# A change to a kernel

A Trainium2 kernel in raw Bass. Each change is traced through the code before it is run; then its result is given, and at the end why.

## The inputs

From the reference program:

~~~python
D_MODEL = 1024
BATCH = 1
SEQ = 512
DEPTH = 1
H_A = 8
DQK_A = D_MODEL // 16
DV_A = D_MODEL // 8
QK_A = H_A * DQK_A
V_A = H_A * DV_A
CHUNK = 64
CONV_K = 4
H_B = 8
HD_B = D_MODEL // 8
W_B = H_B * HD_B
QBLK = 128
D_FF = 4 * D_MODEL
EPS = 1e-6
IN_SIZES = (QK_A, QK_A, V_A, V_A, H_A, H_A, W_B, W_B, W_B, D_MODEL, D_MODEL)
IN_COLS = sum(IN_SIZES)
MLA_HEADS = 8
MLA_Q_RANK = 256
MLA_KV_RANK = 128
MLA_NOPE_DIM = 64
MLA_ROPE_DIM = 32
MLA_QK_DIM = MLA_NOPE_DIM + MLA_ROPE_DIM
MLA_V_DIM = 64
MLA_WIDTH = MLA_HEADS * MLA_V_DIM
DSA_HEADS = 8
DSA_KV_HEADS = 2
DSA_HEAD_DIM = 64
DSA_WIDTH = DSA_HEADS * DSA_HEAD_DIM
DSA_ROT_DIM = DSA_HEAD_DIM // 4
IDX_HEADS = 8
IDX_DIM = 32
IDX_ROT_DIM = IDX_DIM // 4
INDEX_TOPK_MAX = 256
ROPE_THETA = 500000.0
Q_BLOCK = 128
NORM_EPS = 1e-6
D_IN = sum(IN_SPLITS)
_drawn_inputs = setup_inputs
def setup_inputs(seed=0):
    out = dict(first_inputs(seed))
    for name, value in second_inputs(seed + 1).items():
        if name != "x":
            out[name + "_2"] = value
    return out
def setup_inputs(seed=0):
    import zlib
    import numpy as np
    out = dict(_drawn_inputs(seed))
    spreads = {}
    factors = {'b_gate': 8.0,
     'sb_q_norm_g': 3.314,
     'sb_k_norm_g': 3.095,
     'norm_gain_2': 8.0,
     'b_merge_2': 41.744,
     'mla_q_norm_2': 8.0,
     'mla_kv_norm_2': 8.0,
     'mla_q_gain_2': 8.0,
     'mla_k_gain_2': 8.0,
     'dsa_q_gain_2': 8.0,
     'dsa_k_gain_2': 8.0}
    for name, (base, spread) in spreads.items():
        noise = np.random.default_rng([zlib.crc32(name.encode()), seed]).standard_normal(out[name].shape)
        drawn = base * np.exp(spread * noise) if base else spread * noise
        out[name] = __import__('jax').numpy.asarray(drawn.astype(out[name].dtype))
    for name, factor in factors.items():
        out[name] = (out[name] * factor).astype(out[name].dtype)
    return out
~~~

## The kernel

This version passes the check below. Parts that the changes do not touch are left out, as marked.

~~~python
from contextlib import ExitStack
import numpy as np
import concourse.bass as bass
from concourse import mybir
F32 = mybir.dt.float32
F32R = mybir.dt.float32r
ALU = mybir.AluOpType
ACT = mybir.ActivationFunctionType
AX = mybir.AxisListType
P = 128
SEQ = 512
TB = SEQ // P
DM = 1024
KT = DM // P
HEADS = 8
FF = 4096
CHUNKS = FF // DM
EPS = 1e-6
DQK_A = 64
HD_B = 128
NEG = -1.0e30
G_GATES = 0
G_HEADS = 1
G_OUT = G_HEADS + 2 * HEADS
G_MLP = G_OUT + 2
G_END1 = G_MLP + 4 * CHUNKS
T_HEADS = 2
T_OUT = T_HEADS + 8 * HEADS
T_MLP = T_OUT + 8
T_END1 = T_MLP + 16 * CHUNKS
TRI = {0: 0, 1: 512, 3: 896, 2: 1024}
TRI_COLS = 1280
QK_M = 96
NOPE = 64
D_D = 64
KV_D = 2
IDX_D = 32
N_FREQ = 28
TAKEN = -3.0e38
PI = float(np.pi)
TWO_PI_HI = 6.28125
TWO_PI_LO = 2 * PI - TWO_PI_HI
ROUND = 1.5 * 2.0 ** 23
G_C = G_END1
G_K = G_C + 1
G_U = G_K + 1
G_Q = G_U + 1
G_L = G_Q + 1
G_BR = G_L + 8
G_FIN = G_BR + 2
N_GROUPS = G_FIN + 2
T_C = T_END1
T_K = T_C + 4
T_U = T_K + 4
N_U = tuple(T_U + i for i in (0, 4, 9, 14))
N_Q = tuple(T_U + i for i in (8, 13, 18, 19))
T_L = T_U + 20
T_BR = T_L + 24
T_FIN = T_BR + 16
T_END = T_FIN + 8
SIN_MAX = 3.1415925
def program(nc, x_in, wall, gains, head_par, sb_gains, b_if, *rest):
    *block2_in, out = rest
    with ExitStack() as ctx:
        def sb(name, shape, dt=F32):
            return ctx.enter_context(nc.sbuf_tensor(name, shape, dt))
        class Signals(dict):
            def __missing__(self, name):
                self[name] = ctx.enter_context(nc.semaphore(name))
                return self[name]
        S = Signals()
        K = 1024
# ... lines 73 to 99 left out
        def at(name, offset, shape, dt=F32):
            return nc.alloc_sbuf_tensor_at(name, shape, dt, offset=base + int(offset))
# ... lines 102 to 112 left out
        (q_b, k_b, sq_q, sq_k, conv, silu, k_a, v_bT, v_aT, v_b, gate_o, gate_a, gate_b) = [
            at(n, (61 + 2 * i) * K, [P, SEQ]) for i, n in enumerate(names)]
# ... lines 115 to 185 left out
        x2_d = nc.dram_tensor("x2", [SEQ, DM], F32, kind="Internal").ap()
        gates_d = nc.dram_tensor("gates", [3 * KT, P, SEQ], F32, kind="Internal").ap()
        o_d = nc.dram_tensor("heads_out", [KT, P, SEQ], F32, kind="Internal").ap()
        def bcast(ap, shape):
            return ap.broadcast_to(shape)
# ... lines 191 to 193 left out
        def q_pair(j):
            return q_b3[:, :, 2 * j:2 * j + 2]
        LOW = {3: 0, 2: 512, 0: 896, 1: 1024}
        TOPB = {1: 1024, 2: 512, 3: 0}
        proj = ctx.enter_context(nc.psum_tensor("proj", [P, 2, 512], F32))
        pa = ctx.enter_context(nc.psum_tensor("pa", [P, 3 * 512], F32))
        pm = ctx.enter_context(nc.psum_tensor("pm", [P, 3 * 512], F32))
        rows_d = nc.dram_tensor("gate_rows", [HEADS, SEQ], F32, kind="Internal").ap()
        by_tok = pm[:, 0:1024].rearrange("p (b n) -> p b n", b=2)[:, :, 0:2 * (P + 1)].rearrange("p b (q n) -> p b q n", q=2)
        block = ctx.enter_context(nc.Block())
        def tiles_by(g):
            return 2 + 4 * g
        def load_half(g, half, first=False):
            if not first:
                nc.sync.wait_ge(S["w_lo_done"], 2 * g + half - 1)
            nc.sync.dma_start(w_raw[:, half], wall[bass.ds(g, 1), :, 4 * half:4 * half + 4, :]
                              .rearrange("a p k n -> p (a k) n")).then_inc(S[f"w_landed{half}"], 16)
        def split_hi(g, slot, half, first=False, used=None):
            nc.scalar.wait_ge(S[f"w_landed{half}"], 16 * g)
            if not first:
                nc.scalar.wait_ge(S["tile_made"], tiles_by(g - 2) if used is None else used)
            nc.scalar.activation(w_hi[:, slot, 4 * half:4 * half + 4, :], w_raw[:, half], ACT.Copy)\
                .then_inc(S["w_hi_done"], 1)
        def split_lo(g, slot, half):
            nc.vector.wait_ge(S[f"w_landed{half}"], 16 * g)
            nc.vector.wait_ge(S["w_hi_done"], 2 * g + half + 1)
            nc.vector.tensor_tensor(w_lo[:, slot, 4 * half:4 * half + 4, :], w_raw[:, half],
                                    w_hi[:, slot, 4 * half:4 * half + 4, :], ALU.subtract)\
                .then_inc(S["w_lo_done"], 1)
        def project(g, slot, n, bank, j, tokens=False, act=None, kts=KT, k0=0, first=False, ready=None,
                    last=None, cols=512):
            a_hi, a_lo = act or (h_hi, h_lo)
            if not first:
                nc.tensor.wait_ge(S["tile_free"], n - 1)
            c = slice(j * P, (j + 1) * P)
            for k in range(kts):
                if k == 0:
                    nc.tensor.wait_ge(S["w_lo_done"], 2 * g + 1 + k0 // 4)
                elif k + k0 == 4:
                    nc.tensor.wait_ge(S["w_lo_done"], 2 * g + 2)
                if ready:
                    nc.tensor.wait_ge(S[ready[0]], ready[1] + k + 1)
                if last and k == kts - 1:
                    nc.tensor.wait_ge(S[last[0]], last[1])
                for q, (w, a) in enumerate(((w_hi, a_hi), (w_hi, a_lo), (w_lo, a_hi))):
                    if tokens:
                        lhsT, rhs = a[:, k, c], w[:, slot, k0 + k, 0:cols]
                    else:
                        lhsT, rhs = w[:, slot, k0 + k, c], a[:, k, :]
                    mm = nc.tensor.matmul(proj[:, bank, 0:cols if tokens else 512], lhsT, rhs, start=(k == 0 and q == 0),
                                          stop=(k == kts - 1 and q == 2))
            return mm
        def made(mm):
            mm.then_inc(S["tile_made"], 1)
        def norm_bank(k):
            if k < 2:
                return proj[:, k]
            return (pa, pm)[(k - 2) // 3][:, 512 * ((k - 2) % 3):512 * ((k - 2) % 3 + 1)]
        def norm_rstd(r, t):
            nc.scalar.activation(xs[:, t], x_res[:, t], ACT.Square, accum_out=ss[:, r, t:t + 1])\
                .then_inc(S["norm_ss"], 1)
            nc.scalar.wait_ge(S["norm_ss"], TB * r + t + 1)
            nc.scalar.activation(lnv[:, r, t:t + 1], ss[:, r, t:t + 1], ACT.Ln, bias=eps[:, 0:1], scale=1.0 / DM)\
                .then_inc(S["norm_ln"], 1)
            nc.scalar.wait_ge(S["norm_ln"], TB * r + t + 1)
            nc.scalar.activation(rstd[:, r, t:t + 1], lnv[:, r, t:t + 1], ACT.Exp, scale=-0.5).then_inc(S["norm_rstd"], 1)
        def norm_hi(r, k):
            nc.scalar.wait_ge(S["norm_turned"], KT * r + k + 1)
            nc.scalar.activation(h_hi[:, k], norm_bank(k), ACT.Copy, scale=gain[:, KT * r + k:KT * r + k + 1])\
                .then_inc(S["norm_hi"], 1)
        def norm_scale(r, t):
            nc.vector.wait_ge(S["norm_rstd"], TB * r + t + 1)
            nc.vector.tensor_scalar(xs[:, t], x_res[:, t], rstd[:, r, t:t + 1], None, ALU.mult)\
                .then_inc(S["norm_scaled"], 1)
        def norm_lo(r, k):
            nc.vector.wait_ge(S["norm_hi"], KT * r + k + 1)
            nc.vector.scalar_tensor_tensor(h_lo[:, k], norm_bank(k), gain[:, KT * r + k:KT * r + k + 1],
                                           h_hi[:, k], ALU.mult, ALU.subtract).then_inc(S["norm_lo"], 1)
        def norm_pe(r, tiles_before):
            if tiles_before:
                nc.tensor.wait_ge(S["tile_free"], tiles_before)
            for t in range(TB):
                nc.tensor.wait_ge(S["norm_scaled"], TB * r + t + 1)
                for k in range(KT):
                    mm = nc.tensor.transpose(norm_bank(k)[:, t * P:(t + 1) * P], xs[:, t, k * P:(k + 1) * P], ident[:, :])
                    if t == TB - 1:
                        mm.then_inc(S["norm_turned"], 1)
# ... lines 281 to 283 left out
        ANGLES = [
# ... lines 285 to 297 left out
        def _(sp_):
            nc.sync.wait_ge(S["x_first2"], 16)
            for half in (0, 1):
                ks = slice(4 * half, 4 * half + 4)
                nc.sync.dma_start(wg_raw[:, ks], wall[G_GATES, :, ks, 0:P]).then_inc(S["wg_landed"], 16)
            load_half(1, 0, first=True)
            load_half(1, 1, first=True)
            for i, name in enumerate(("o_stored", "gates_stored0", "gates_stored1")):
                nc.sync.dma_start(tick[:, 24 + 3 * i:27 + 3 * i], block2_in[3][:, 0:3]).then_inc(S[name], 16)
# ... lines 307 to 316 left out
        @block.gpsimd
        def _(pool):
            gp = nc.gpsimd
            gp.memset(eps[:, 0:1], EPS).then_inc(S["consts"], 1)
            gp.memset(ident[:, :], 0.0).then_inc(S["c0"], 1)
            gp.memset(ones[:, :], 1.0).then_inc(S["c0"], 1)
            gp.wait_ge(S["c0"], 2)
            gp.affine_select(out=ident[:, :], in_=ident[:, :], compare_op=ALU.not_equal, fill=1.0, base=0,
                             pattern=[[-1, P]], channel_multiplier=1).then_inc(S["consts"], 1)
            for dst, src in ((gain, gains), (bif, b_if), (hp, head_par), (sbg, sb_gains), (c_gain, c_gains),
                             (merge_bias, b_merge)):
                gp.dma_start(dst[:], src).then_inc(S["par_landed"], 16)
            gp.memset(one_row[:, :], 1.0).then_inc(S["consts"], 1)
            gp.memset(eps[:, 1:2], EPS * QK_M).then_inc(S["consts"], 1)
            gp.memset(eps[:, 2:3], EPS * D_D).then_inc(S["consts"], 1)
            gp.memset(v_a[:, :, P:P + 1], 1.0).then_inc(S["consts"], 1)
            gp.tensor_copy(ones_r[:, :], ones[:, :]).then_inc(S["consts"], 1)
            gp.wait_ge(S["rows_ready"], 1)
            gp.dma_start(rows_d, g_out[:, 0, :]).then_inc(S["rows_stored"], 16)
            gp.wait_ge(S["rows_stored"], 16)
            for h in range(HEADS):
                if h:
                    gp.wait_ge(S["head_done"], h + 1)
                gp.dma_start(bc[:, :], rows_d[bass.ds(h, 1)].broadcast_to([P, SEQ])).then_inc(S["bc_landed"], 16)
                gp.wait_ge(S["silu_done"], h + 1)
                gp.dma_start(k_a[0:DQK_A, :], silu[DQK_A:P, :]).then_inc(S["ka_landed"], 16)
                gp.wait_ge(S["z_sb"], 2 * h + 2)
                for buf, fill, name in ((keep, 1.0, "keep_masked"), (beta, 0.0, "beta_masked")):
                    for i in range(TB):
                        d = buf[:, LOW[i] + P * i:LOW[i] + P * (i + 1)]
                        gp.affine_select(out=d, in_=d, compare_op=ALU.is_gt, fill=fill, base=0,
                                         pattern=[[-1, P]], channel_multiplier=1).then_inc(S[name], 1)
                gp.wait_ge(S["p_done"], h + 1)
                for i in range(TB):
                    d = decay[:, TRI[i]:TRI[i] + P]
                    gp.affine_select(out=d, in_=d, compare_op=ALU.is_ge, fill=0.0, base=0,
                                     pattern=[[1, P]], channel_multiplier=-1).then_inc(S["p_masked"], 1)
            x_tiles = x_in.rearrange("(t p) d -> p t d", p=P)
            gp.wait_ge(S["a_done"], HEADS)
            for t in (0, 1):
                gp.dma_start(x_res[:, t], x_tiles[:, t]).then_inc(S[f"x_again{t}"], 16)
            gp.wait_ge(S["pv_b_made"], HEADS)
            for t in (2, 3):
                gp.dma_start(x_res[:, t], x_tiles[:, t]).then_inc(S["x_again2"], 16)
            gp.wait_ge(S["head_done"], HEADS + 1)
            for dst, src in ((pos_i, positions), (freqs, inv_freq.broadcast_to([P, N_FREQ])),
                             (rope_g, wide_gains.broadcast_to([P, 96]))):
                gp.dma_start(dst[:], src).then_inc(S["par_landed"], 16)
            gp.wait_ge(S["tile_free"], T_END1)
            gp.dma_start(x2_d.rearrange("(t p) d -> p t d", p=P), x_res[:, :, :]).then_inc(S["x2_stored"], 16)
# ... lines 367 to 394 left out
        def _(act):
# ... lines 396 to 401 left out
            for t in range(TB):
                if t % 2:
                    a.wait_ge(S["sq_dve"], t // 2 + 1)
                else:
                    a.wait_ge(S[f"x_first{t}"], 16)
                    a.activation(xs[:, t], x_res[:, t], ACT.Square, accum_out=ss[:, 0, t:t + 1])\
                        .then_inc(S["norm_ss"], 1 if t == 0 else TB - 1)
                    a.wait_ge(S["norm_ss"], 1 if t == 0 else TB)
                a.activation(lnv[:, 0, t:t + 1], ss[:, 0, t:t + 1], ACT.Ln, bias=eps[:, 0:1], scale=1.0 / DM)\
                    .then_inc(S["norm_ln"], 1)
# ... lines 412 to 416 left out
            for k in range(KT):
                norm_hi(0, k)
            split_hi(1, 1, 0, first=True)
            split_hi(1, 1, 1, first=True)
            a.wait_ge(S["tile_made"], 2)
            a.activation(g_i[:, :], proj[0:HEADS, 1], ACT.Identity, bias=bif[:, 0:1]).then_inc(S["tile_free"], 1)
# ... lines 423 to 431 left out
            with a.Fori(0, HEADS) as h:
# ... lines 433 to 461 left out
                a.activation(v_aT[:, :], proj[:, 0], ACT.Copy).then_inc(S["tile_free"], 1)
                a.activation(silu[:, :], conv[:, :], ACT.Sigmoid).then_inc(S["silu_sig"], 1)
                a.preload_act_table_set("natural_log_exp_and_others")
                split_hi(ga + 2, 1, 1)
# ... lines 466 to 528 left out
            def evac(n, dst, src=None, wait=None):
                a.wait_ge(S["tile_made"], n + 1)
                a.activation(dst, proj[:, n % 2, 0:512] if src is None else src, ACT.Copy).then_inc(S["tile_free"], 1)
            def split(g):
                for hf in (0, 1):
                    split_hi(g, g % 2, hf)
            def root(n, summed, r, bias):
                a.wait_ge(S["c_summed"], summed)
                a.activation(r, r, ACT.Ln, bias=bias).then_inc(S["c_ln"], 1)
                a.wait_ge(S["c_ln"], n)
                a.activation(r, r, ACT.Exp, scale=-0.5).then_inc(S["c_root"], 1)
            def latent_squares(t):
                a.wait_ge(S["rope"], 4 * (4 + t))
                a.wait_ge(S["tile_free"], N_U[t] + 4)
                a.activation(sq_qa[:, :], q_a2[:, t], ACT.Square).then_inc(S["c_squared"], 1)
                a.activation(sq_ka[:, :].rearrange("p (h d) -> p h d", h=HEADS), k_a3[:, t, :, 0:NOPE], ACT.Square)\
                    .then_inc(S["c_squared"], 1)
            def latent_root(t):
                root(TB + t + 1, 3 * t + 3, qk_ss[:, t], eps[:, 1:2])
            def latent_evac(t):
                n = N_U[t]
                a.wait_ge(S["tile_free"], n)
                for q, dst in enumerate((q_a2[:, t, 0:512], q_a2[:, t, 512:768], k_a3[:, t, :, 0:NOPE], v_a2[:, t])):
                    src = proj[:, (n + q) % 2, 0:256 if q == 1 else 512]
                    if q == 2:
                        src = src.rearrange("p (h d) -> p h d", h=HEADS)
                    a.wait_ge(S["tile_made"], n + q + 1)
                    a.activation(dst, src, ACT.Copy).then_inc(S["tile_free"], 1)
            def evac_k(t):
                n = T_K + t
                a.wait_ge(S["tile_made"], n + 1)
                a.activation(kv_b2[:, :, t], proj[:, n % 2, 0:256].rearrange("p (w d) -> p w d", w=2), ACT.Copy)
                a.activation(t_k[:, t], proj[:, n % 2, 256:512], ACT.Copy).then_inc(S["tile_free"], 1)
            def idx_rel(h):
                a.wait_ge(S["idx_made"], h + 1)
                if h >= 2:
                    a.wait_ge(S["idx_sum"], 4 * (h - 1))
                a.activation(rel[h % 2][:, :], (pm if h % 2 else pa)[:, 0:TRI_COLS], ACT.Relu).then_inc(S["idx_relu"], 1)
            split(G_K)
            for t in range(TB):
# ... lines 569 to 619 left out
            def sparse_square(j, x):
                a.wait_ge(S["tile_free"], T_L)
                a.activation(sq_b[j if j == "k" else min(j, 1)][:, :, :].rearrange("p t (h d) -> p t h d", h=2), x, ACT.Square)\
                    .then_inc(S["c_squared"], 1)
            def sparse_root(j):
                if j == "k":
                    r = kb_ss[:, :, :].rearrange("p t h -> p (t h)")
                    a.wait_ge(S["c_summed"], 14)
                    a.activation(r, r, ACT.Ln, bias=eps[:, 0:1], scale=1.0 / D_D).then_inc(S["c_ln"], 1)
                    a.wait_ge(S["c_ln"], 10)
                    a.activation(r, r, ACT.Exp, scale=-0.5).then_inc(S["c_root"], 1)
                else:
                    root(9 + j + (j > 0), 13 + j + (j > 0), qb_ss[:, j].rearrange("p t h -> p (t h)"), eps[:, 2:3])
            def latent_turns(u, B):
                X = (pa, pm)[u]
                a.wait_ge(S[f"qk_turned{u}"], B + 1)
                a.activation(qT[u][0:QK_M, :], X[0:QK_M, 0:512], ACT.Copy, scale=c_gain[0:QK_M, 3:4]).then_inc(S[f"qk_sb{u}"], 1)
                a.activation(kT[u][0:QK_M, :], X[0:QK_M, 512:1024], ACT.Copy, scale=c_gain[0:QK_M, 4:5])\
                    .then_inc(S[f"qk_sb{u}"], 1)
            def sparse_q(B):
                a.wait_ge(S["qk_turned0"], B + 1)
                a.activation(qT[0][:, :], pm[:, 1024:1536], ACT.Copy, scale=c_gain[:, 5:6]).then_inc(S["qk_sb0"], 1)
            def sparse_k():
                a.wait_ge(S["qk_turned1"], 5)
                for i in range(KV_D):
                    a.activation(kT[i][:, :], pm[:, 512 * i:512 * (i + 1)], ACT.Copy, scale=c_gain[:, 6:7])\
                        .then_inc(S["qk_sb1"], 1)
            def head_exp(u, B):
                a.wait_ge(S[f"nmax{u}"], B + 1)
                for i in range(TB):
                    x = p_sb[u][:, LOW[i]:LOW[i] + P * (i + 1)]
                    a.activation(x, x, ACT.Exp, bias=mx[:, u, i:i + 1], accum_out=row_sum[:, u, i:i + 1])\
                        .then_inc(S[f"p_exp{u}"], 1)
            def head_pT(u, B):
                X = (pa, pm)[u]
                a.wait_ge(S[f"p_turned{u}"], B + 1)
                a.activation(pT[u][:, :], X[:, 0:TRI_COLS], ACT.Copy).then_inc(S[f"pT_sb{u}"], 1)
            def head_out(B, o):
                a.wait_ge(S["pv"], B + 1)
                a.activation(o, pa[:, 0:512], ACT.Copy).then_inc(S["o_sb"], 1)
            def gate_sigmoid(i):
                a.wait_ge(S["o_times_g"], i + 1)
                a.activation(g_all[:, i], g_all[:, i], ACT.Sigmoid).then_inc(S["g_sig"], 1)
            def gated_hi(i):
                a.wait_ge(S["o_gated"], i + 1)
                a.activation(og_hi[:, i], o_all[:, i], ACT.Copy).then_inc(S["oh_hi"], 1)
            def gate(c, s, i):
                n = T_L + 6 * c + 3 * s + i
                q = (s + i) % 2
                a.wait_ge(S["tile_made"], n + 1)
                a.wait_ge(S[f"gates_stored{q}"], 16 * (3 * c + (3 * s + i) // 2) + 16)
                a.activation(gate_st[:, q], proj[:, q], ACT.Copy).then_inc(S["tile_free"], 1)
                a.wait_ge(S["tile_free"], n + 1)
                a.dma_start(gates_d[bass.ds(n - T_L, 1)].rearrange("a p n -> p (a n)"), gate_st[:, q])\
                    .then_inc(S[f"gates_stored{q}"], 16)
# ... lines 675 to 727 left out
            def merge_gates(js):
                for j in js:
                    a.wait_ge(S["m_landed0" if j < 5 else "m_landed1" if j < 10 else "m_landed2"], 16)
                    a.activation(m_all[:, j], m_all[:, j], ACT.Sigmoid, bias=merge_bias[:, j:j + 1]).then_inc(S["m_sig"], 1)
            merge_gates((0, 1))
# ... lines 733 to 749 left out
        def _(dve):
# ... lines 751 to 754 left out
            def square_sum(t):
                v.wait_ge(S[f"x_first{t}"], 16)
                v.tensor_tensor_reduce(xs[:, t], x_res[:, t], x_res[:, t], 1.0, 0.0, ALU.mult, ALU.add, ss[:, 0, t:t + 1])\
                    .then_inc(S["sq_dve"], 1)
# ... lines 759 to 788 left out
            for i, dst in enumerate((a_col, e_col)):
                v.tensor_copy(dst[:, :, :], pm[:, TB * HEADS * i:TB * HEADS * (i + 1)].rearrange("p (t h) -> p t h", h=HEADS))\
                    .then_inc(S["a_col"], 1)
            v.wait_ge(S["a_col"], 2)
            with v.Fori(0, HEADS) as h:
# ... lines 794 to 799 left out
                split_lo(ga + 1, 0, 0)
                for j, sq in enumerate((sq_q, sq_k)):
                    v.wait_ge(S["tile_free"], T_HEADS + 8 * h + j + 1)
                    v.tensor_tensor(sq_lo[:, j], sq[:, :], sq_hi[:, j], ALU.subtract).then_inc(S["sq_lo"], 1)
                split_lo(ga + 1, 0, 1)
                for j, (raw, r) in enumerate(((q_b, sq_q), (k_b, sq_k))):
                    v.wait_ge(S["rms_b"], 2 * h + j + 1)
                    v.scalar_tensor_tensor(raw[:, :], raw[:, :], sbg[:, j:j + 1], r[:, :], ALU.mult, ALU.mult)\
                        .then_inc(S["qk_normed"], 1)
                v.wait_ge(S["par_head"], 3 * h + 3)
                v.wait_ge(S["pad_zero"], h + 2)
                v.wait_ge(S["tile_free"], T_HEADS + 8 * h + 3)
                v.tensor_scalar(conv[:, :], qk_pad[:, 0:SEQ], par[:, 0:1], None, ALU.mult).then_inc(S["conv"], 1)
                for j in range(1, 4):
                    v.wait_ge(S["conv"], 4 * h + j)
                    v.scalar_tensor_tensor(conv[:, :], qk_pad[:, j:j + SEQ], par[:, j:j + 1], conv[:, :],
                                           ALU.mult, ALU.add).then_inc(S["conv"], 1)
                split_lo(ga + 2, 1, 0)
                v.wait_ge(S["bc_landed"], 16 * h + 16)
                for i in range(TB):
                    v.tensor_scalar(decay[:, TRI[i]:TRI[i] + SEQ - P * i], bc[:, P * i:], col[:, i:i + 1], 0.0,
                                    ALU.add, ALU.min).then_inc(S["arg_a"], 1)
                v.wait_ge(S["silu_sig"], h + 1)
                v.tensor_tensor(silu[:, :], silu[:, :], conv[:, :], ALU.mult).then_inc(S["silu_done"], 1)
                v.wait_ge(S["keep_masked"], 4 * h + 4)
                for i in (3, 2, 1, 0):
                    n = P * (i + 1)
                    x, o = keep[:, LOW[i]:LOW[i] + n], kept[:, LOW[i]:LOW[i] + n]
                    v.tensor_tensor_scan(o[:, ::-1], x[:, ::-1], ones[:, 0:1].broadcast_to([P, n]), 1.0, ALU.mult, ALU.mult)\
                        .then_inc(S["kept"], 1)
                v.wait_ge(S["beta_masked"], 4 * h + 4)
                v.wait_ge(S["kept"], 4 * h + 4)
                v.tensor_tensor(beta[:, 0:TRI_COLS - 1], beta[:, 0:TRI_COLS - 1], kept[:, 1:TRI_COLS], ALU.mult)\
                    .then_inc(S["a_done"], 1)
                split_lo(ga + 2, 1, 1)
                v.wait_ge(S["s_made"], h + 1)
                v.wait_ge(S["decay_exp"], h + 1)
                v.scalar_tensor_tensor(decay[:, :], pm[:, 0:TRI_COLS], DQK_A ** -0.5, decay[:, :], ALU.mult, ALU.mult)\
                    .then_inc(S["p_done"], 1)
                v.wait_ge(S["num_sq"], 4 * h + 4)
                for i, (sign, least) in enumerate(((-1.0, floor[:, :]), (1.0, tok[:, 0]))):
                    if i:
                        v.wait_ge(S["den_dve"], 3 * h + 1)
                    v.scalar_tensor_tensor(tok[:, 0].rearrange("p (b q) -> p b q", b=2), by_tok[:, :, :, P], sign,
                                           least.rearrange("p (b q) -> p b q", b=2), ALU.mult, ALU.max)\
                        .then_inc(S["den_dve"], 1)
                v.wait_ge(S["den_dve"], 3 * h + 2)
                v.scalar_tensor_tensor(tok[:, 1], tok[:, 0], EPS * P, tok[:, 0], ALU.mult, ALU.mult).then_inc(S["den_dve"], 1)
                v.wait_ge(S["den_dve"], 3 * h + 3)
# ... lines 849 to 854 left out
                v.wait_ge(S["gate_sig"], 2 * h + 1)
                v.scalar_tensor_tensor(scl[:, :], pm[:, 1024:1536], par[:, 4:5], gate_o[:, :], ALU.mult, ALU.mult)\
                    .then_inc(S["y"], 1)
                v.wait_ge(S["gate_sig"], 2 * h + 2)
# ... lines 859 to 872 left out
            for g in range(G_OUT, G_MLP):
                split_lo(g + 1, (g + 1) % 2, 0)
                for t in range(TB):
                    n = T_OUT + 4 * (g - G_OUT) + t
                    v.wait_ge(S[f"x_again{min(t, 2)}"], 16 if t < 2 else 32)
                    v.wait_ge(S["tile_free"], n)
                    v.wait_ge(S["tile_made"], n + 1)
# ... lines 880 to 935 left out
            def rope(x, T, h, half, tab_c, tab_s, scratch):
                x1, x2 = x[:, :, :, 0:half], x[:, :, :, half:2 * half]
                A_, B_ = [b[:, 0:T * h * 2 * half].rearrange("p (t h d) -> p t h d", t=T, h=h) for b in scratch]
                def tab(b, i0, i1):
                    return b[:, :, None, i0:i1].broadcast_to([P, T, h, i1 - i0])
# ... lines 941 to 950 left out
            def split(g):
                for hf in (0, 1):
                    split_lo(g, g % 2, hf)
            def latent_sums(t):
                v.wait_ge(S["c_squared"], TB + 2 * t + 1)
                v.tensor_reduce(qk_ss[:, t, 0:HEADS], sq_qa[:, :].rearrange("p (h d) -> p h d", d=QK_M), AX.X, ALU.add)\
                    .then_inc(S["c_summed"], 1)
                v.wait_ge(S["c_squared"], TB + 2 * t + 2)
                v.tensor_reduce(qk_ss[:, t, HEADS:], sq_ka[:, :].rearrange("p (h d) -> p h d", d=NOPE), AX.X, ALU.add)\
                    .then_inc(S["c_summed"], 1)
                v.wait_ge(S["c_summed"], 3 * t + 2)
                v.tensor_scalar(qk_ss[:, t, HEADS:], qk_ss[:, t, HEADS:], c_ss[:, t, 2:3], None, ALU.add)\
                    .then_inc(S["c_summed"], 1)
            def latent_rope(t):
                v.wait_ge(S["c_summed"], 3 * t + 3)
                rope(q_a3[:, t:t + 1, :, NOPE:QK_M], 1, HEADS, 16, mq_c[:, t:t + 1], mq_s[:, t:t + 1], scratch)
            def latent_keys(t):
                v.wait_ge(S["c_root"], TB + t + 1)
                r = qk_ss[:, t, HEADS:, None]
                v.tensor_tensor(k_a3[:, t, :, 0:NOPE], k_a3[:, t, :, 0:NOPE], r.broadcast_to([P, HEADS, NOPE]), ALU.mult)\
                    .then_inc(S["ka_done"], 1)
                v.tensor_tensor(k_a3[:, t, :, NOPE:QK_M], t_c[:, t, None, 384:416].broadcast_to([P, HEADS, 32]),
                                r.broadcast_to([P, HEADS, 32]), ALU.mult).then_inc(S["ka_done"], 1)
            def idx_add(h):
                v.wait_ge(S["idx_relu"], h + 1)
                if h:
                    v.wait_ge(S["idx_sum"], 4 * h)
                for i in range(TB):
                    c = slice(LOW[i], LOW[i] + P * (i + 1))
                    v.scalar_tensor_tensor(idx[:, c], rel[h % 2][:, c], w_idx[:, i, h:h + 1],
                                           idx[:, c] if h else causal[:, 384 - P * i:512], ALU.mult, ALU.add)\
                        .then_inc(S["idx_sum"], 1)
            split(G_K)
            for t in range(TB):
                v.wait_ge(S["c_root"], t + 1)
                for m, c in enumerate((slice(0, 256), slice(256, 384))):
                    v.tensor_scalar(t_c[:, t, c], t_c[:, t, c], c_ss[:, t, m:m + 1], None, ALU.mult).then_inc(S["c_scaled"], 1)
            rope(t_c[:, :, 384:416].rearrange("p t (h d) -> p t h d", h=1), TB, 1, 16, mk_c, mk_s, scratch)
# ... lines 989 to 995 left out
            for m in range(3):
                v.wait_ge(S["c_hi"], m + 1)
                dst, hi = (cq_lo[:, m], cq_hi[:, m]) if m < 2 else (ckv_lo[:, 0], ckv_hi[:, 0])
                v.scalar_tensor_tensor(dst, pa[:, 512 * m:512 * (m + 1)], c_gain[:, m:m + 1], hi, ALU.mult, ALU.subtract)\
                    .then_inc(S["c_lo"], 1)
# ... lines 1001 to 1032 left out
            def sparse_sums(n, j, dst):
                v.wait_ge(S["c_squared"], n)
                v.tensor_reduce(dst, sq_b[j][:, :, :].rearrange("p t (h d) -> p t h d", h=2), AX.X, ALU.add)\
                    .then_inc(S["c_summed"], 1)
            def sparse_rope(j):
                v.wait_ge(S["c_summed"], 13 + j + (j > 0))
                rope(q_pair(j)[:, :, :, 0:16], TB, 2, 8, dq_c, dq_s, rope_s[min(j, 1)])
            def sparse_keys():
                v.wait_ge(S["c_root"], 10)
                v.tensor_tensor(k_b3, k_b3, kb_ss[:, :, :, None].broadcast_to([P, TB, KV_D, D_D]), ALU.mult)\
                    .then_inc(S["kb_scaled"], 1)
                v.wait_ge(S["kb_scaled"], 1)
                v.wait_ge(S["c_summed"], 14)
                rope(k_b3[:, :, :, 0:16], TB, KV_D, 8, dk_c, dk_s, rope_s["k"])
            holds = [0]
            def held(value, name):
                v.wait_ge(S[name], value)
                v.memset(tick[:, holds[0]:holds[0] + 1], 0.0)
                holds[0] = (holds[0] + 1) % 24
            def head_max(u, B, mask, scale):
                X = (pa, pm)[u]
                held(B + 1, f"scores{u}")
                for i in range(TB):
                    c = slice(LOW[i], LOW[i] + P * (i + 1))
                    v.tensor_tensor_reduce(p_sb[u][:, c], X[:, c], mask(i), scale(i), -3.0e38, ALU.add, ALU.max,
                                           mx[:, u, i:i + 1]).then_inc(S[f"smax{u}"], 1)
                v.wait_ge(S[f"smax{u}"], 4 * B + 4)
                v.tensor_scalar(mx[:, u, :], mx[:, u, :], -1.0, None, ALU.mult).then_inc(S[f"nmax{u}"], 1)
            def head_norm(u, B):
                v.wait_ge(S[f"p_exp{u}"], 4 * B + 4)
                v.reciprocal(row_sum[:, u, :], row_sum[:, u, :]).then_inc(S[f"rden{u}"], 1)
                v.wait_ge(S[f"rden{u}"], B + 1)
                for i in range(TB):
                    x = p_sb[u][:, LOW[i]:LOW[i] + P * (i + 1)]
                    v.tensor_scalar(x, x, row_sum[:, u, i:i + 1], None, ALU.mult).then_inc(S[f"p_norm{u}"], 1)
            def top(b, r):
                held(12 * b + 3 * r + 1, "top_out")
                for i in range(1, TB):
                    v.max(top8[:, i - 1, :], idx[:, LOW[i]:LOW[i] + P * (i + 1)]).then_inc(S["top_max"], 1)
                held(12 * b + 3 * r + 3, "top_max")
                for i in range(1, TB):
                    x = idx[:, LOW[i]:LOW[i] + P * (i + 1)]
                    v.match_replace(x, top8[:, i - 1, :], x, TAKEN).then_inc(S["top_out"], 1)
# ... lines 1076 to 1097 left out
            def times_g(i):
                v.tensor_tensor(o_all[:, i], o_all[:, i], g_all[:, i], ALU.mult).then_inc(S["o_times_g"], 1)
            def gated(i):
                v.wait_ge(S["g_sig"], i + 1)
                v.tensor_tensor(o_all[:, i], o_all[:, i], g_all[:, i], ALU.mult).then_inc(S["o_gated"], 1)
            def low(i):
                v.wait_ge(S["oh_hi"], i + 1)
                v.tensor_tensor(og_lo[:, i], o_all[:, i], og_hi[:, i], ALU.subtract).then_inc(S["oh_lo"], 1)
# ... lines 1106 to 1129 left out
            def merged_low(i):
                v.wait_ge(S["mg_hi"], i + 1)
                v.tensor_tensor(h_lo[:, i], m_all[:, KT + i], h_hi[:, i], ALU.subtract).then_inc(S["mg_lo"], 1)
# ... lines 1133 to 1163 left out
        def _(pe):
            t_ = nc.tensor
            t_.wait_ge(S["consts"], 2)
            norm_pe(0, 0)
            t_.wait_ge(S["w_lo_done"], 2)
            for k in range(KT):
                t_.wait_ge(S["norm_lo"], max(k, 1) + 1)
                for q, (w, a) in enumerate(((wg_hi, h_hi), (wg_hi, h_lo), (wg_lo, h_hi))):
                    mm = t_.matmul(proj[:, 1], w[:, k, :], a[:, k, :], start=(k == 0 and q == 0),
                                   stop=(k == KT - 1 and q == 2))
            mm.then_inc(S["tile_made"], 2)
            t_.wait_ge(S["consts"], 7)
            def gate_rows():
                t_.wait_ge(S["rows_a"], 1)
                for t in range(TB):
                    t_.transpose(pm[:, HEADS * t:HEADS * (t + 1)], g_a[:, t * P:(t + 1) * P], ident[0:HEADS, 0:HEADS])
                t_.wait_ge(S["rows_act"], 4)
                for t in range(TB):
                    mm = t_.transpose(pm[:, HEADS * (TB + t):HEADS * (TB + t + 1)], g_out[:, 1, t * P:(t + 1) * P],
                                      ident[0:HEADS, 0:HEADS])
                mm.then_inc(S["a_turned"], 1)
            def head(h, first=False):
                n = T_HEADS + 8 * h
                ga = G_HEADS + 2 * h
                def tile(j):
                    made(project(ga + j // 4, (1 + j // 4) % 2, n + j, j % 2, j % 4, first=first and j == 0))
                def triangle(out_, lhsT, rhs, rows=P):
                    for i in range(TB):
                        mm = t_.matmul(out_[:, TRI[i]:TRI[i] + SEQ - P * i], lhsT[0:rows, P * i:P * (i + 1)],
                                       rhs[0:rows, P * i:], start=True, stop=True)
                    return mm
                def weighted(out_, keys, weights):
                    for i in range(TB):
                        mm = t_.matmul(out_[:, P * i:SEQ], keys(i), weights[:, TRI[i]:TRI[i] + SEQ - P * i],
                                       start=(i == 0), stop=(i == TB - 1))
                    return mm
                tile(0)
                tile(1)
                if first:
                    gate_rows()
                tile(2)
                t_.wait_ge(S["head_done"], h + 1)
                for j in range(2):
                    t_.wait_ge(S["sq_lo"], 2 * h + j + 1)
                    t_.matmul(pa[:, 512 * j:512 * (j + 1)], ones_r[:, :], sq_hi[:, j], start=True, stop=False)
                    t_.matmul(pa[:, 512 * j:512 * (j + 1)], ones_r[:, :], sq_lo[:, j], start=False, stop=True)\
                        .then_inc(S["ssq_made"], 1)
                tile(3)
                t_.wait_ge(S["qk_normed"], 2 * h + 2)
                for i in range(TB):
                    mm = t_.matmul(pa[:, LOW[i]:LOW[i] + P * (i + 1)], q_b[:, P * i:P * (i + 1)], k_b[:, 0:P * (i + 1)],
                                   start=True, stop=True)
                mm.then_inc(S["z_made"], 1)
                tile(4)
                tile(5)
                t_.wait_ge(S["tile_free"], n + 5)
                t_.wait_ge(S["z_sb"], 2 * h + 2)
                for m, vT in enumerate((v_bT, v_aT)):
                    for i in range(TB):
                        mm = t_.transpose(pa[:, 512 * m + P * i:512 * m + P * (i + 1)], vT[:, P * i:P * (i + 1)], ident[:, :])
                mm.then_inc(S["v_turned"], 1)
                t_.wait_ge(S["a_col"], 2)
                t_.wait_ge(S["ka_landed"], 16 * h + 16)
                triangle(pm, k_a, silu, DQK_A).then_inc(S["s_made"], 1)
                tile(6)
                t_.wait_ge(S["a_done"], h + 1)
                t_.wait_ge(S["v_sb"], 2 * h + 2)
                for j in range(TB):
                    for i in range(j, TB):
                        o = TRI[j] + P * (i - j)
                        mm = t_.transpose(pa[:, o:o + P], beta[:, LOW[i] + P * j:LOW[i] + P * (j + 1)], ident[:, :])
                mm.then_inc(S["a_turned_b"], 1)
                t_.wait_ge(S["p_masked"], 4 * h + 4)
                for t in range(TB):
                    for i in range(t + 1):
                        o = TRI[i] + P * (t - i)
                        mm = t_.matmul(by_tok[:, t // 2, t % 2, :], decay[:, o:o + P], v_a[:, i, :],
                                       start=(i == 0), stop=(i == t))
                mm.then_inc(S["num_made"], 1)
                tile(7)
                t_.wait_ge(S["y_tok"], h + 1)
                for t in range(TB):
                    mm = t_.transpose(pm[:, 1024 + P * t:1024 + P * (t + 1)], y_tok[:, P * t:P * (t + 1)], ident[:, :])
                mm.then_inc(S["y_turned"], 1)
                t_.wait_ge(S["a_b"], h + 1)
                weighted(pa[:, 0:512], lambda i: v_b[:, P * i:P * (i + 1)], aT).then_inc(S["pv_b_made"], 1)
            head(0, first=True)
            with t_.Fori(1, HEADS) as h:
                head(h)
            t_.wait_ge(S["head_done"], HEADS)
            for g in range(G_OUT, G_MLP):
                for t in range(TB):
                    i = 4 * (g - G_OUT) + t
                    made(project(g, g % 2, T_OUT + i, i % 2, t, tokens=True, act=(y_hi, y_lo),
                                 last=("head_done", HEADS + 1) if i == 0 else None))
            norm_pe(1, T_MLP)
            with t_.Fori(0, CHUNKS) as c:
                g = G_MLP + 4 * c
                n = T_MLP + 16 * c
                for i in range(8):
                    made(project(g + i // 4, (1 + i // 4) % 2, n + i, i % 2, i % 4, ready=("norm_lo", KT) if i == 0 else None))
                for i in range(8, 16):
                    made(project(g + i // 4, (1 + i // 4) % 2, n + i, i % 2, i % 4,
                                 tokens=True, act=(act_hi, act_lo), ready=("a_lo_done", 8 * c) if i == 8 else None))
            norm_pe(2, T_END1)
            def tokens(g, n0, tiles, cols=512):
                for t in tiles:
                    made(project(g, g % 2, n0 + t, (n0 + t) % 2, t, tokens=True, cols=cols,
                                 ready=("norm_lo", 2 * KT) if g == G_C and t == 0 else None))
            def queries(t):
                made(project(G_Q, G_Q % 2, N_Q[t], N_Q[t] % 2, t, tokens=True))
            def latents(t):
                if t == 0:
                    t_.wait_ge(S["c_lo"], 3)
                for q, (act_, kts, k0, cols) in enumerate((((cq_hi, cq_lo), 2, 0, 512), ((cq_hi, cq_lo), 2, 2, 256),
                                                           ((ckv_hi, ckv_lo), 1, 4, 512), ((ckv_hi, ckv_lo), 1, 5, 512))):
                    n = N_U[t] + q
                    made(project(G_U, G_U % 2, n, n % 2, t, tokens=True, act=act_, kts=kts, k0=k0, cols=cols))
            def idx_pair(p):
                if p == 0:
                    t_.wait_ge(S["qi_sb"], 3)
                else:
                    t_.wait_ge(S["idx_relu"], 2 * p)
                g = p // 2
                for i in range(TB):
                    for u, X in enumerate((pa, pm)):
                        rows = slice(IDX_D * ((2 * p + u) % 4), IDX_D * ((2 * p + u) % 4 + 1))
                        mm = t_.matmul(X[:, LOW[i]:LOW[i] + P * (i + 1)], t_c[rows, i, P * g:P * (g + 1)],
                                       t_c[rows, 0:i + 1, 256:384], start=True, stop=True)
                        if i == TB - 1:
                            mm.then_inc(S["idx_made"], 1)
# ... lines 1295 to 1309 left out
            for g in range(2):
                for t in range(TB):
                    mm = t_.transpose(pm[:, 512 * g + P * t:512 * g + P * (t + 1)], t_k[:, t, P * g:P * (g + 1)], ident[:, :])
            mm.then_inc(S["qi_turned"], 1)
            queries(0)
# ... lines 1315 to 1324 left out
            def gate(B, s, i):
                made(project(G_L + B, 1 - s, T_L + 3 * B + i, (s + i) % 2, i))
            def latent_turn(u, B):
                X = (pa, pm)[u]
                if u == 0 and B:
                    t_.wait_ge(S["o_sb"], B)
                h0 = QK_M * (2 * B + u)
                for w, src in enumerate((q_a2, k_a2)):
                    for t in range(TB):
                        mm = t_.transpose(X[0:QK_M, 512 * w + P * t:512 * w + P * (t + 1)], src[:, t, h0:h0 + QK_M], ident[:, :])
                mm.then_inc(S[f"qk_turned{u}"], 1)
            def latent_scores(u, B):
                X = (pa, pm)[u]
                t_.wait_ge(S[f"qk_sb{u}"], 2 * B + 2)
                for i in range(TB):
                    mm = t_.matmul(X[:, LOW[i]:LOW[i] + P * (i + 1)], qT[u][0:QK_M, P * i:P * (i + 1)],
                                   kT[u][0:QK_M, 0:P * (i + 1)], start=True, stop=True)
                mm.then_inc(S[f"scores{u}"], 1)
            def sparse_turn_q(B):
                t_.wait_ge(S["pT_sb1"], B)
                t_.wait_ge(S["rope"], 4 * (9 if B == 4 else 6 + B))
                for t in range(TB):
                    mm = t_.transpose(pm[:, 1024 + P * t:1024 + P * (t + 1)], q_b2[:, t, P * (B - 4):P * (B - 3)], ident[:, :])
                mm.then_inc(S["qk_turned0"], 1)
            def sparse_turn_k():
                t_.wait_ge(S["k_dup"], 2 * KV_D)
                t_.wait_ge(S["pT_sb1"], 4)
                for i in range(KV_D):
                    for t in range(TB):
                        mm = t_.transpose(pm[:, 512 * i + P * t:512 * i + P * (t + 1)], k_dup[i][:, t, :], ident[:, :])
                mm.then_inc(S["qk_turned1"], 1)
            def sparse_scores(B):
# ... lines 1357 to 1359 left out
                for i in (2, 0, 1, 3):
                    if i == 3:
                        t_.wait_ge(S["o_sb"], B)
                    for u, X in enumerate((pa, pm)):
                        r = slice(D_D * u, D_D * (u + 1))
                        mm = t_.matmul(X[:, LOW[i]:LOW[i] + P * (i + 1)], qT[0][r, P * i:P * (i + 1)],
                                       k[r, 0:P * (i + 1)], start=True, stop=True)
                        if i == 3:
                            mm.then_inc(S[f"scores{u}"], 1)
            def head_pT(u, B):
                X = (pa, pm)[u]
                t_.wait_ge(S[f"p_norm{u}"], 4 * B + 4)
                for j in range(TB):
                    for i in range(j, TB):
                        o = TRI[j] + P * (i - j)
                        mm = t_.transpose(X[:, o:o + P], p_sb[u][:, LOW[i] + P * j:LOW[i] + P * (j + 1)], ident[:, :])
                mm.then_inc(S[f"p_turned{u}"], 1)
            def head_pv(B):
                for u in range(2):
                    t_.wait_ge(S[f"pT_sb{u}"], B + 1)
                for i in range(TB):
                    for u in range(2):
                        c = D_D * (2 * B + u) if B < 4 else D_D * ((B - 4) // 2)
                        mm = t_.matmul(pa[D_D * u:D_D * (u + 1), P * i:SEQ], (v_a2 if B < 4 else kv_b2[:, 1])[:, i, c:c + D_D],
                                       pT[u][:, TRI[i]:TRI[i] + SEQ - P * i], start=(i == 0), stop=(i == TB - 1))
                mm.then_inc(S["pv"], 1)
            t_.wait_ge(S["rope"], 4 * 8)
# ... lines 1387 to 1422 left out
def k_tiles(a):
    return a.reshape(-1, P, a.shape[1]).transpose(1, 0, 2)
def lay_out(v):
    v = {name: np.asarray(a) for name, a in v.items()}
    one = {name: a[0] for name, a in v.items()}
    wall = np.zeros((N_GROUPS, P, KT, 512), np.float32)
    sizes = (512, 512, 1024, 1024, HEADS, HEADS, 1024, 1024, 1024, 1024, 1024)
    q_a, k_a, v_a, o_a, i_a, f_a, q_b, k_b, v_b, g_a, g_b = np.split(k_tiles(one["w_in"]), np.cumsum(sizes)[:-1], axis=2)
# ... lines 1431 to 1486 left out
def kernel(**inputs):
# ... lines 1488 to 1491 left out
    for name, a in lay_out(inputs).items():
        a = np.ascontiguousarray(a)
        arrays[f"in_{name}"] = a
        args.append(nc.dram_tensor(f"in_{name}", a.shape, mybir.dt.from_np(a.dtype), kind="ExternalInput").ap())
    args.append(nc.dram_tensor("result", (SEQ, DM), F32, kind="ExternalOutput").ap())
# ... lines 1497 to 1500 left out
~~~

## The check

Each version is built for the chip and then run in the instruction-level simulator with its race detector on. The run must end, and the outputs must be finite and agree with the reference within bounds. A version can fail by a data race, a semaphore race, a deadlock, NaN or inf, wrong values, a read of memory that it has not written, or a refusal by the build. The simulator fills memory that was never written with NaN and refuses most reads of bytes that still belong to an earlier tile.

## Change 1, to the kernel above

~~~diff
--- before.py
+++ after.py
@@ -338,8 +338,6 @@
                 if h:
                     gp.wait_ge(S["head_done"], h + 1)
                 gp.dma_start(bc[:, :], rows_d[bass.ds(h, 1)].broadcast_to([P, SEQ])).then_inc(S["bc_landed"], 16)
-                gp.wait_ge(S["silu_done"], h + 1)
-                gp.dma_start(k_a[0:DQK_A, :], silu[DQK_A:P, :]).then_inc(S["ka_landed"], 16)
                 gp.wait_ge(S["z_sb"], 2 * h + 2)
                 for buf, fill, name in ((keep, 1.0, "keep_masked"), (beta, 0.0, "beta_masked")):
                     for i in range(TB):
@@ -821,6 +819,9 @@
                                     ALU.add, ALU.min).then_inc(S["arg_a"], 1)
                 v.wait_ge(S["silu_sig"], h + 1)
                 v.tensor_tensor(silu[:, :], silu[:, :], conv[:, :], ALU.mult).then_inc(S["silu_done"], 1)
+                v.wait_ge(S["silu_done"], 3 * h + 1)
+                v.tensor_copy(k_a[0:DQK_A, :], silu[DQK_A:P, :]).then_inc(S["silu_done"], 1)
+                v.tensor_copy(k_a[DQK_A:P, :], silu[0:DQK_A, :]).then_inc(S["silu_done"], 1)
                 v.wait_ge(S["keep_masked"], 4 * h + 4)
                 for i in (3, 2, 1, 0):
                     n = P * (i + 1)
@@ -1187,10 +1188,10 @@
                 ga = G_HEADS + 2 * h
                 def tile(j):
                     made(project(ga + j // 4, (1 + j // 4) % 2, n + j, j % 2, j % 4, first=first and j == 0))
-                def triangle(out_, lhsT, rhs, rows=P):
+                def triangle(out_, lhsT, rhs):
                     for i in range(TB):
-                        mm = t_.matmul(out_[:, TRI[i]:TRI[i] + SEQ - P * i], lhsT[0:rows, P * i:P * (i + 1)],
-                                       rhs[0:rows, P * i:], start=True, stop=True)
+                        mm = t_.matmul(out_[:, TRI[i]:TRI[i] + SEQ - P * i], lhsT[:, P * i:P * (i + 1)],
+                                       rhs[:, P * i:], start=True, stop=True)
                     return mm
                 def weighted(out_, keys, weights):
                     for i in range(TB):
@@ -1223,8 +1224,13 @@
                         mm = t_.transpose(pa[:, 512 * m + P * i:512 * m + P * (i + 1)], vT[:, P * i:P * (i + 1)], ident[:, :])
                 mm.then_inc(S["v_turned"], 1)
                 t_.wait_ge(S["a_col"], 2)
-                t_.wait_ge(S["ka_landed"], 16 * h + 16)
-                triangle(pm, k_a, silu, DQK_A).then_inc(S["s_made"], 1)
+                t_.wait_ge(S["silu_done"], 3 * h + 3)
+                for i in (0, 1, 3, 2):
+                    keys, queries_ = (k_a, silu) if i % 2 == 0 else (silu, k_a)
+                    r = slice(0, DQK_A) if i % 2 == 0 else slice(DQK_A, P)
+                    mm = t_.matmul(pm[:, TRI[i]:TRI[i] + SEQ - P * i], keys[r, P * i:P * (i + 1)], queries_[r, P * i:],
+                                   start=True, stop=True)
+                mm.then_inc(S["s_made"], 1)
                 tile(6)
                 t_.wait_ge(S["a_done"], h + 1)
                 t_.wait_ge(S["v_sb"], 2 * h + 2)
~~~

### Trace

1. The diff, hunk by hunk.
- Hunk 1 (GpSimd): removes `gp.wait_ge(S["silu_done"], h + 1)` and the DMA of `silu[64:128]` into `k_a[0:64]`, with its increment of `ka_landed`.
- Hunk 2 (VectorE): adds a wait `silu_done >= 3h+1` and two copies, `k_a[0:64] <- silu[64:128]` and `k_a[64:128] <- silu[0:64]`, each adding 1 to `silu_done`.
- Hunk 3 (TensorE): `triangle` loses `rows`.
- Hunk 4 (TensorE): the wait on `ka_landed` becomes `silu_done >= 3h+3`. Four matmuls into `pm`, order i = 0, 1, 3, 2, use operand partitions 0:64 for even i and 64:128 for odd i. The last increments `s_made`.

2. Counts of `silu_done`. Per head: the multiply gives 1, the copies give 2.
- h=0: multiply reaches 1, VectorE waits for 1, copies reach 3, TensorE waits for 3.
- h=3: start 9, multiply 10 = 3·3+1, copies 12 = 3·3+3.
- h=7: start 21, then 22 and 24 = 3·7+3.
All increments come from VectorE. The value 3h+1 is reachable only by the multiply, because both copies sit behind that wait. The value 3h+3 needs both copies. Can head h+1's multiply fill the count early? It would come after both copies have been issued and after `v.wait_ge(S["s_made"], h + 1)`, which needs TensorE past its wait. No ambiguity. The printed code has no other waiter on `silu_done` or `ka_landed`; lines 433 to 461, 466 to 528 and 849 to 872 are left out.

3. Values. `silu` holds queries on partitions 0:64 and keys on 64:128, as the old call `triangle(pm, k_a, silu, DQK_A)` shows with `k_a[0:64]` taken from `silu[64:128]`.
- Even i: keys `k_a[0:64]` (keys), queries `silu[0:64]` (queries).
- Odd i: keys `silu[64:128]` (keys), queries `k_a[64:128]`, a copy of `silu[0:64]` (queries).
Column slices are those of the old `triangle`: lhsT [64, 128], rhs [64, 512 − 128i]. The products are identical. `k_a` is `[P, SEQ]`, so partitions 64:128 lie inside it, and the second copy writes them in every head before TensorE's wait passes.

4. Legality of the copies. Each has one SBUF input, fp32, 64 partitions, starting at 64 or 0, and the output starts at 0 or 64. The Trainium skill, "VectorE: DVE Perf Modes", names the refusal and the hang for instructions with two SBUF inputs in different quadrants, not for an input and an output that start in different ones. Input and output are distinct tensors. Whether the build accepts a 64-partition shift is not settled by a printed line; both starts are quadrant-aligned, and this stays a small open risk.

5. Neighbours on VectorE. Before: the multiply writes `silu`, and `v.wait_ge(S["silu_done"], 3 * h + 1)` orders the read. The two copies write disjoint partitions of `k_a`. After: the scans touch `keep` and `kept` only.

6. Does the copy of head h overwrite `k_a` while TensorE still reads head h−1's? VectorE passed `v.wait_ge(S["s_made"], h)` in head h−1, before `p_done`. That increment sits on the last matmul, and the Trainium skill, "TensorE: Matmul & The Clock Gate", states that matmuls finish in program order, also across concurrent tiles. Closed. TensorE now reads `silu[64:128]` too, under the same `s_made` as its old read of `silu[0:64]`, so ScalarE's next Sigmoid into `silu` needs nothing new for it. VectorE's reads of `silu` in the multiply and the two copies precede `p_done` and are covered by TensorE's wait for 3h+3, hence by `s_made`.

7. The removed GpSimd wait. What follows it is `gp.wait_ge(S["z_sb"], 2 * h + 2)` and the masks on `keep` and `beta`, then `p_done` before `decay`. Did the masks lean on `silu_done`? They touch bytes filled under `z_sb`, and earlier readers of head h−1 lie behind `gp.wait_ge(S["head_done"], h + 1)`. `k_a` is placed by offset, so aliasing matters: the old DMA wrote `k_a[0:64]` at the same point, after the multiply. The half 64:128 is newly written; the placements that would show its users under other names sit in left-out lines, and the printed head loop shows none.

8. PSUM banks of the four matmuls. `pm` has three banks of 512 columns.
- i=0: TRI 0, width 512, columns 0:512, bank 0, rows 0:64.
- i=1: TRI 512, width 384, columns 512:896, bank 1, rows 64:128.
- i=3: TRI 896, width 128, columns 896:1024, bank 1, rows 64:128.
- i=2: TRI 1024, width 256, columns 1024:1280, bank 2, rows 0:64.
The Trainium skill, "PSUM — Partial Sum Buffer", warns that TensorE writes from different row tiles into one bank collide unless synchronised. Do two row tiles share a bank here? Bank 1 is the only shared bank, and i=1 and i=3 are both odd, so both use rows 64:128, one row tile. Banks 0 and 2 are written from rows 0:64 alone. No collision within the four. Every matmul has `start=True, stop=True`, so the clearing of bits in bank 1 by i=3 leaves i=1's data intact and nothing accumulates.

9. Neighbours on TensorE. Before: the transposes write `pa`, and `tile(5)` writes `proj`; different banks. After: `tile(6)` writes `proj`, then transposes write `pa`. The next writes into `pm` banks 0 and 1 are the full-height `by_tok` matmuls, behind `t_.wait_ge(S["p_masked"], 4 * h + 4)`, which follows `p_done`, which follows `s_made`. Ordered by semaphores. Earlier TensorE writes into `pm`: for h=0 the `gate_rows` transposes into bank 0, ordered by `a_turned` and `t_.wait_ge(S["a_col"], 2)`; for later heads the four score matmuls, the `by_tok` matmuls and the `y_tok` transposes of head h−1, whose results feed `y` and lie behind `t_.wait_ge(S["head_done"], h + 1)`. Both operands of each matmul start at the same partition, 0 or 64, the output starts at partition 0, a legal tile position.

10. Deadlock. VectorE's new wait depends only on its own previous instruction. TensorE's wait for 3h+3 depends on `silu_sig`, as the old DMA did through `silu_done`. VectorE reaches the copies before `keep_masked`, so no new cycle forms. `triangle` has lost its only printed caller; a caller in left-out lines would use the default full height, unchanged. No space is added.

11. Weighing. Counts match on every trip, values are the same products, and every new read has its writer and wait. The riskiest new access is the pair of matmuls into `pm` bank 1 from rows 64:128 beside those from rows 0:64; the line `r = slice(0, DQK_A) if i % 2 == 0 else slice(DQK_A, P)` with TRI placing i=1 and i=3 in one bank closes it. Remaining risks are a refusal of the partition-shifted copies and an alias of `k_a[64:128]` in left-out lines, neither shown by printed code. The version is expected to pass.

Verdict before the run: it passes the check (chance of passing: 82 in 100).

### Result

The version passed the check. It also gave the right result on a Trainium2 chip.

## Why change 1 passed

A near version failed with a data race:

~~~text
PsumBankConflict: PSUM bank conflict (core 0): PE WRITE(pm) and the earlier PE WRITE(pm) both use PSUM bank 6, partitions 0-31, and nothing orders them: the earlier instruction is PE instruction #226 and engine PE is only synchronized with PE instructions through #192. PSUM collision: two Tensor Engine matmuls from different row tiles (stationary operands at SBUF partitions 64 and 0, tiling mode 64x128) write the same PSUM bank quadrant (partitions 0-127 and 0-127) without ordering. The PE array runs different row tiles of one tiling mode concurrently; on trn2 this is NRT error 1004 (PSUM_COLLISION) at 4 or more fp32 columns per matmul and silently wrong sums at 1-2 columns.
[cut]
~~~

From that version to this one:

~~~diff
--- before.py
+++ after.py
@@ -1226,7 +1226,7 @@
                 t_.wait_ge(S["a_col"], 2)
                 t_.wait_ge(S["silu_done"], 3 * h + 3)
-                for i in (0, 1, 2, 3):
-                    keys, queries_ = (k_a, silu) if i in (0, 3) else (silu, k_a)
-                    r = slice(0, DQK_A) if i in (0, 3) else slice(DQK_A, P)
+                for i in (0, 1, 3, 2):
+                    keys, queries_ = (k_a, silu) if i % 2 == 0 else (silu, k_a)
+                    r = slice(0, DQK_A) if i % 2 == 0 else slice(DQK_A, P)
                     mm = t_.matmul(pm[:, TRI[i]:TRI[i] + SEQ - P * i], keys[r, P * i:P * (i + 1)], queries_[r, P * i:],
                                    start=True, stop=True)
~~~

The weak place is the four score matmuls into `pm`, which now come from two row tiles, partitions 0:64 and 64:128, with no wait between them. With `TRI = {0: 0, 1: 512, 3: 896, 2: 1024}`, i=0 fills columns 0:512, i=1 fills 512:896, i=3 fills 896:1024 and i=2 fills 1024:1280. Only the middle bank of `pm` has two writers, i=1 and i=3. The line `r = slice(0, DQK_A) if i % 2 == 0 else slice(DQK_A, P)` puts both on rows 64:128, one row tile.

The near version used `if i in (0, 3)`, so i=1 ran from partition 64 and i=3 from partition 0, into the same bank. The message names no loop index, but "partitions 64 and 0" on one bank of `pm` fits this pair alone: i=0 and i=2 each have a bank to themselves. The rule is that writes from different row tiles of one tiling mode into one bank and quadrant need ordering; the message and the Trainium skill, "PSUM — Partial Sum Buffer", agree, and i=3 writes 128 columns, above the message's 4. The original `triangle` shared that bank safely because all four matmuls used rows 0:64. The loop order also differs; no run of the parity version in order 0, 1, 2, 3 is shown.

The trace in hindsight. Step 8 decided it: the bank map and the finding that i=1 and i=3 share rows 64:128 match the near version's conflict. Three steps slip in detail without touching the verdict. Step 2 calls lines 849 to 872 left out, but only 849 to 854 and 859 to 872 are. Step 5 says that the scans touch `keep` and `kept` only, but they also read `ones[:, 0:1]`. Step 9 omits the transposes of `norm_pe(0, 0)`, which write all three banks of `pm` for k = 5, 6, 7 and lie behind TensorE's waits on `norm_lo`. The counts 3h+1 and 3h+3 recount to 1 and 3, 10 and 12, 22 and 24.

The passing check and the right result on the chip settle both open doubts for this kernel: the build accepts the partition-shifted copies (step 4), and the new write to `k_a[64:128]` harmed no alias (step 7). Steps 2, 6, 7 and 9 rested partly on left-out lines: other waiters on `silu_done`, the wait before the Sigmoid into `silu`, and the producers of `z_sb` and `head_done`. The caller of `triangle` that step 10 allows for in left-out lines cannot exist: `triangle` is local to `head`, which is printed whole.

To carry over. When matmuls are spread over operand partitions 0:64 and 64:128 with no wait between them, map each output's columns to its PSUM bank and check that writers of the same bank and quadrant all come from one row tile.
